# A change to a kernel

A Trainium2 kernel in Tile. Each change is traced through the code before it is run; then its result is given, and at the end why.

## The inputs

From the reference program:

~~~python
D_MODEL = 1024
BATCH = 1
SEQ = 2048
DEPTH = 1
CHUNK = 64
N_META = 16
D_CONV = D_MODEL // 2
N_SB_HEADS = 8
SB_HEAD_DIM = 64
D_SB = N_SB_HEADS * SB_HEAD_DIM
D_MIX = D_CONV + D_SB
CONV_WIDTH = 31
Q_BLOCK = 128
D_IN_PROJ = 3 * D_CONV + 4 * D_SB
RMS_EPS = 1e-6
LN_EPS = 1e-5
kernel_name = "hymba_conformer_stickbreaking_trunk"
_drawn_inputs = setup_inputs
def setup_inputs(seed: int = 0) -> dict:
    key = jax.random.key(seed)
    ks = jax.random.split(key, 12)
    f32 = jnp.float32
    nrm = lambda k, shape, s: jax.random.normal(k, shape, f32) * s
    return {
        "x": nrm(ks[0], (BATCH, SEQ, D_MODEL), 1.0),
        "meta_tokens": nrm(ks[1], (N_META, D_MODEL), 1.0),
        "pre_norm_g": 1.0 + nrm(ks[2], (DEPTH, D_MODEL), 0.02),
        "post_norm_g": 1.0 + nrm(ks[3], (DEPTH, D_MODEL), 0.02),
        "w_in": nrm(ks[4], (DEPTH, D_MODEL, D_IN_PROJ), D_MODEL ** -0.5),
        "conv_w": nrm(ks[5], (DEPTH, CONV_WIDTH, D_CONV), CONV_WIDTH ** -0.5),
        "conv_b": nrm(ks[6], (DEPTH, D_CONV), 0.02),
        "conv_ln_g": 1.0 + nrm(ks[7], (DEPTH, D_CONV), 0.02),
        "conv_ln_b": nrm(ks[8], (DEPTH, D_CONV), 0.02),
        "w_pw2": nrm(ks[9], (DEPTH, D_CONV, D_CONV), D_CONV ** -0.5),
        "b_pw2": nrm(ks[10], (DEPTH, D_CONV), 0.02),
        "w_out": nrm(ks[11], (DEPTH, D_MIX, D_MODEL), D_MIX ** -0.5),
    }
def setup_inputs(seed=0):
    import zlib
    import numpy as np
    out = dict(_drawn_inputs(seed))
    spreads = {}
    factors = {'post_norm_g': 4.248,
     'conv_b': 3.023,
     'conv_ln_g': 4.783,
     'conv_ln_b': 5.923,
     'b_pw2': 3.341}
    for name, (base, spread) in spreads.items():
        noise = np.random.default_rng([zlib.crc32(name.encode()), seed]).standard_normal(out[name].shape)
        drawn = base * np.exp(spread * noise) if base else spread * noise
        out[name] = __import__('jax').numpy.asarray(drawn.astype(out[name].dtype))
    for name, factor in factors.items():
        out[name] = (out[name] * factor).astype(out[name].dtype)
    return out
~~~

## The kernel

This version passes the check below. Parts that the changes do not touch are left out, as marked.

~~~python
from collections import deque
from contextlib import ExitStack
import numpy as np
import concourse.bass as bass
import concourse.tile as tile
from concourse import mybir
from concourse._compat import with_exitstack
from concourse.masks import make_identity
F32 = mybir.dt.float32
F32R = mybir.dt.float32r
BF16 = mybir.dt.bfloat16
AF = mybir.ActivationFunctionType
ALU = mybir.AluOpType
PSUM = bass.MemoryType.PSUM
DRAM = bass.MemoryType.DRAM
P = 128
D = 1024
KD = D // P
SEQ = 2048
NM = 16
TC = 512
NCH = SEQ // TC
NTB = TC // P
CC = 512
NJ = CC // P
NH = 8
HD = 64
CW = 31
HIST = CW - 1
NPROJ = 3584
OC = 256
MS = NM + 1
SCALE = HD ** -0.5
EV, WB, RAWS, PR, EHL = 6, 4, 2, 9, 4
APART = (), (), (2, 3), (1, 2, 3)
LAGS, LEAD = 1.5, 0.2
TAP, APART_TAP = 0.67, 1.25
EARLY = 6
LAG = 3
WINDOW = 10.0
BANKS = {"mm": 2, "T": 4, "av": 1, "cv": 1}
G_A, G_B, G_CG, G_Q, G_K, G_V, G_SG = (4 * i for i in range(7))
def slab_keys():
    for g in range(NPROJ // P):
        for k in range(0, KD, 4):
            yield "w_in", g * P, P, k
    for j in range(NJ):
        yield "w_pw2", j * P, P, 0
    for n in range(0, D, OC):
        for k in range(0, KD, 2):
            yield "w_out", n, OC, k
SHARES = (29.8, 172.7), (73.1, 217.8), (116.0, 217.8), (160.4, 138.3)
def extent(ap):
    return ap.offset, ap.offset + sum((n - 1) * abs(d) for d, n in list(ap.ap)[1:])
class Clock:
    def __init__(self):
        self.ready, self.used, self.free, self.rings, self.bufs = {}, {}, {}, {}, {}
        self.dma = 0.0
        self.soon = []
    def writers(self, ap, before=None):
        return [e for e in self.soon if e.touches(e.outs, ap) and (not before or e.n < before)]
    def readers(self, ap):
        return [e for e in self.soon if e.touches(e.ins, ap)]
    def at(self, ap, before=None):
        late = self.writers(ap, before)
        if late:
            return max(e.at() for e in late) + 1.5
        parts = self.ready.get(ap.name)
        if not parts:
            return 0.0
        lo, hi = extent(ap)
        hit = [t for o, t in parts.items() if lo <= o <= hi]
        return max(hit or parts.values())
    def take(self, tag, bufs, name):
        ring = self.rings.setdefault(tag, deque())
        self.bufs[tag] = bufs
        if len(ring) == bufs:
            self.free[name] = self.used.get(ring.popleft(), 0.0)
        ring.append(name)
    def oldest(self, tag, bufs):
        ring = self.rings.get(tag, ())
        return ring[0] if len(ring) == bufs else None
    def next_free(self, tag, n=1):
        ring = self.rings.get(tag, ())
        late = [0.0]
        for name in list(ring)[: max(0, n - (self.bufs.get(tag, n) - len(ring)))]:
            late.append(self.used.get(name, 0.0))
            late += [e.at() + 1.5 for e in self.soon if name in e.names]
        return max(late)
class Later:
    count = 0
    def __init__(self, clock, what, ins, outs, engine, date, room):
        self.clock, self.what, self.ins, self.outs = clock, what, ins, outs
        self.engine, self.date, self.room = engine, date, room
        Later.count += 1
        self.n = Later.count
        self.names = {getattr(a, "name", a) for a in (*ins, *outs)}
    @staticmethod
    def touches(mine, ap):
        for m in mine:
            if isinstance(m, str) or isinstance(ap, str):
                if m == ap:
                    return True
            elif m.name == ap.name:
                (a, b), (c, d) = extent(m), extent(ap)
                if a <= d and c <= b:
                    return True
        return False
    def at(self):
        t = max([self.date] + [self.clock.at(a, self.n) for a in self.ins])
        if self.room:
            t = max(t, self.clock.next_free(self.room))
        return t
class Engine:
    def __init__(self, clock, engine, cost, wait, run):
        self.clock, self.engine, self.cost, self.wait, self.run = clock, engine, cost, wait, run
        self.now = self.work = 0.0
        self.gap = None
    def __getattr__(self, name):
        call = getattr(self.engine, name)
        def issue(out, *args, **kw):
            c = self.clock
            outs = [out] + [kw[k] for k in ("accum_out",) if k in kw]
            ins = [a for a in (*args, *kw.values()) if hasattr(a, "ap")]
# ... lines 125 to 130 left out
            near = [a for a in ins if a.space != DRAM]
            when = max([c.at(a) for a in near] + [c.free.get(out.name, 0.0)]) + self.wait
            if self.gap:
                self.gap(when)
            n = max(int(np.prod(a.shape[1:])) for a in (out, *args) if hasattr(a, "shape"))
            busy, late = self.cost(name, n, kw)
            start = max(self.now, when)
            self.now = start + busy
            self.work += busy
            done = self.now + late
            if name == "dma_start":
                size = 4 * int(np.prod(out.shape))
                c.dma = max(c.dma, start + 1.6) + size / 370e3
                done = c.dma + 0.7
            for a in outs:
                c.ready.setdefault(a.name, {})[a.offset] = done
            for a in (*outs, *near):
                c.used[a.name] = max(c.used.get(a.name, 0.0), done)
            return call(out, *args, **kw)
        return issue
def pe_cost(name, n, kw):
    return max(4.5e-3 + n * 4.41e-4, 0.108 if n >= 64 else 0.06), 0.19
def dve_cost(name, n, kw):
    if "scan" in name:
        return 0.06 + 2.21e-3 * n, 0.085
    return (0.06 if name == "tensor_tensor" else 0.125) + 1.055e-3 * n, 0.085
def act_cost(name, n, kw):
    extra = sum(hasattr(kw.get(k), "ap") for k in ("scale", "bias")) * 0.08
    return 0.07 + 8.33e-4 * n + extra + (0.15 if "accum_out" in kw else 0.0), 0.1
def pool_cost(name, n, kw):
    if "dma" in name:
        return 0.575, 0.0
    if name == "tensor_tensor":
        return (0.52 if n <= 8 else 0.05 + 2.34e-3 * n), 0.06
    return 0.12 + 9e-4 * n, 0.06
def sp_cost(name, n, kw):
    return 0.42, 0.0
class Stream:
    def __init__(self, pieces, engine):
        self.pieces, self.engine, self.done = pieces, engine, 0.0
        self.need = next(pieces, None)
    def at(self):
        return self.need() if self.need else float("inf")
    def go(self):
        before = self.engine.work
        self.need = next(self.pieces, None)
        self.done += self.engine.work - before
@with_exitstack
def trunk(ctx: ExitStack, tc: tile.TileContext, x, meta, cpack, post_g, wpack, out):
    nc = tc.nc
    w_in, w_pw2, w_out = "w_in", "w_pw2", "w_out"
    clock = Clock()
    soon = clock.soon
    def run(e):
        if e in soon:
            soon.remove(e)
            e.what()
    def force(mark):
        for e in clock.writers(mark):
            run(e)
    def when(what, ins, outs=(), engine=None, date=0.0, tag=None):
        soon.append(Later(clock, what, ins, outs, engine, date, tag))
    pe = Engine(clock, nc.tensor, pe_cost, 0.15, run)
    dve = Engine(clock, nc.vector, dve_cost, 0.04, run)
    act = Engine(clock, nc.scalar, act_cost, 0.04, run)
    pool = Engine(clock, nc.gpsimd, pool_cost, 0.04, run)
    sp = Engine(clock, nc.sync, sp_cost, 0.0, run)
    def in_us(t, what, ins=(), outs=()):
        when(what, ins, outs, date=pe.now + t)
    slab_at = {key: wpack[i] for i, key in enumerate(slab_keys())}
    const = ctx.enter_context(tc.tile_pool(name="const", bufs=1))
    sb = ctx.enter_context(tc.tile_pool(name="sb", bufs=1))
    ps = ctx.enter_context(tc.tile_pool(name="ps", bufs=1, space=PSUM))
    dr = ctx.enter_context(tc.tile_pool(name="dr", bufs=1, space=DRAM))
    hold = set()
    def room(tag, bufs):
        while True:
            old = clock.oldest(tag, bufs)
            assert old not in hold, old
            late = [e for e in soon if old in e.names]
            if not late:
                return
            run(late[0])
    def T(tag, shape, bufs, dt=F32):
        room(tag, bufs)
        t = sb.tile(shape, dt, tag=tag, name=tag, bufs=bufs)
        clock.take(tag, bufs, t.name)
        return t
    def PT(tag, shape):
        bufs = BANKS[tag]
        room(tag, bufs)
        t = ps.tile(shape, F32, tag=tag, name=tag, bufs=bufs)
        clock.take(tag, bufs, t.name)
        return t
    def need(*aps, tag=None, given=None, evs=0):
        def at():
            if given and not given():
                return 1e6
            t = max([clock.at(a) for a in aps] + [0.0])
            if tag:
                t = max(t, clock.next_free(tag))
            if evs:
                t = max(t, clock.next_free("ev", evs) - 1.0)
            return t + 0.1
        return at
    ident = const.tile([P, P], F32, name="ident")
    make_identity(nc, ident)
    cp = const.tile([P, NJ * CW + KD + 4 * NJ], F32, name="cp")
    cw = cp[:, 0 : NJ * CW].rearrange("p (j w) -> p j w", w=CW)
    o = NJ * CW
    preg = cp[:, o : o + KD]
    o += KD
    convb = cp[:, o : o + NJ]
    lng = cp[:, o + NJ : o + 2 * NJ]
    lnb = cp[:, o + 2 * NJ : o + 3 * NJ]
    bpw = cp[:, o + 3 * NJ : o + 4 * NJ]
    nhalf = const.tile([P, 1], F32, name="nhalf")
    nc.gpsimd.memset(nhalf, -0.5)
    tri = const.tile([P, TC], F32, name="tri")
    nc.gpsimd.memset(tri, 0.0)
    one = nc.gpsimd.to_reg(1.0)
    nc.gpsimd.affine_select(
        tri[:, TC - P :], tri[:, TC - P :], pattern=[[-1, P]], compare_op=ALU.is_gt, fill=one,
        base=0, channel_multiplier=1,
    )
    vcol = [const.tile([P, NJ, NTB], F32, name=f"vcol{i}") for i in range(2)]
    zcol = const.tile([P, 1], F32, name="zcol")
    nc.gpsimd.memset(zcol, 0.0)
    vm = const.tile([P, 2, NJ, P], F32R, name="vm")
    km = const.tile([P, 2, NJ, 2 * NM], F32R, name="km")
    zt = const.tile([P, TC], F32, name="zt")
    cm = const.tile([P, NTB, NH, MS], F32, name="cm")
    sgm = const.tile([P, NTB, NH, MS], F32, name="sgm")
    ct = [const.tile([P, HIST + TC], F32, name=f"ct{j}") for j in range(NJ)]
    def clear():
        for j in range(NJ):
            nc.gpsimd.memset(ct[j][:, 0 : HIST - NM], 0.0)
        nc.gpsimd.memset(km.bitcast(F32), 0.0)
        nc.gpsimd.memset(vm.bitcast(F32), 0.0)
        nc.gpsimd.memset(cm, 0.0)
        nc.gpsimd.memset(sgm, 0.0)
    kscr = dr.tile([NH, 2, HD, NM + SEQ], F32, name="kscr")
    qscr = dr.tile([NJ, 2, P, NM + SEQ], F32, name="qscr")
    vscr = dr.tile([NJ, NM + SEQ, 2 * P], F32, name="vscr")
    sscr = dr.tile([NCH, NJ, P, TC], F32, name="sscr")
    gscr = dr.tile([NCH, NJ, P, TC], F32, name="gscr")
# ... lines 277 to 279 left out
    def step():
        for e in list(soon):
            if e in soon and e.at() <= pe.now + LEAD and (
                e.engine is None or e.engine.now <= pe.now + LAGS
            ):
                run(e)
        while taps and dve.now + TAP <= pe.now + LAGS:
            tap()
        while taps_apart and pool.now + APART_TAP <= pe.now + LAGS:
            tap_apart()
    def tap():
        if next(taps[0], None) is None:
            taps.popleft()
    def tap_apart():
        if next(taps_apart[0], None) is None:
            taps_apart.popleft()
    def fill_gap(when):
        dve.gap = None
        while taps and dve.now + TAP <= when:
            tap()
        dve.gap = fill_gap
    dve.gap = fill_gap
    def rstd_of(acc, n, eps, rows=P, cols=1):
        v = T("st1", [P, cols], 4)
        pool.tensor_scalar(v[:rows], acc[:rows], 1.0 / n, eps, op0=ALU.mult, op1=ALU.add)
        r = T("st2", [P, cols], 8)
        pool.tensor_tensor(
            r[:rows], v[:rows], nhalf[:rows].to_broadcast([rows, cols]), op=ALU.pow
        )
        return r
    def ev():
        return T("ev", [P, 1 + NM + TC], EV)[:, : NM + TC]
    def sumsq(t, rows=P):
        junk = T("ev", [P, D], EV, BF16)
        acc = T("st0", [P, 1], 4)
        act.activation(junk[:rows], t, AF.Square, accum_out=acc[:rows])
        return acc
    def split(y, hi, lo, eng=pool, then=None):
        def high():
            act.activation(hi, y, AF.Copy)
            when(low, [hi, y], [lo])
        def low():
            eng.tensor_tensor(lo, y, hi.bitcast(F32), op=ALU.subtract)
            if then:
                then()
        when(high, [y], [hi, lo])
    def finish_off(pieces):
        while True:
            try:
                next(pieces)
            except StopIteration as e:
                return e.value
    def specs():
        def cols(g):
            for j in range(NJ):
                yield w_in, (g + j) * P, P, 0, KD
        def proj_specs(c):
            for j in range(NJ):
                yield w_in, (G_B + j) * P, P, 0, KD
                yield w_in, (G_A + j) * P, P, 0, KD
            yield from cols(G_K)
            yield from cols(G_V)
            yield from cols(G_Q)
        def out_specs(k0, k1):
            for n in range(0, D, OC):
                yield w_out, n, OC, k0, k1
        def chunk(c):
            yield from cols(G_SG)
            if c > 0:
                yield from out_specs(0, KD)
            yield from cols(G_CG)
            for j in range(NJ):
                yield w_pw2, j * P, P, 0, NJ
            yield from proj_specs(c + 1) if c + 1 < NCH else out_specs(0, KD - 1)
# ... lines 354 to 363 left out
    wscr = dr.tile([len(again), P, 2, 4 * P], F32, name="wscr")
    place = {key: wscr[i] for i, key in enumerate(again)}
    order = []
    there = set()
    for turn, (w, n0, cols, ka, kb) in specs():
        step_k = 4 * P // cols
        for k0 in range(ka, kb, step_k):
            key = w, n0, cols, k0
            n = (min(k0 + step_k, kb) - k0) * cols
            kept, save = key in there, key not in there and key in place and turn > 0
            if save:
                there.add(key)
            order.append((key, n, kept, save))
    todo_w = deque(order)
    whole = [key for key, n, kept, save in order if not kept]
    at = {key: i for i, key in enumerate(slab_keys())}
    todo_raw = deque(zip(whole[::2], whole[1::2]))
    raws, ready, held, tags = deque(), deque(), [], deque()
    def load_raw():
        while todo_raw and len(raws) < RAWS:
            a, b = todo_raw.popleft()
            assert at[b] == at[a] + 1
            raw = T("wr", [P, 2, 4 * P], RAWS)
            sp.dma_start(raw, wpack[at[a] : at[a] + 2].rearrange("i p n -> p i n"))
            raws.append([raw, 0])
    def prepare(most=WB):
        while most and todo_w:
            if tags.count("w") < WB:
                tag, bufs = "w", WB
            elif not (raws or todo_raw) and tags.count("wr") < RAWS:
                tag, bufs = "wr", RAWS
            else:
                return
            tags.append(tag)
            most -= 1
            key, n, kept, save = todo_w.popleft()
            both = T(tag, [P, 2, 4 * P], bufs, F32R)[:, :, :n]
            if kept:
                sp.dma_start(both.bitcast(F32), place[key][:, :, :n])
            else:
                if not raws:
                    load_raw()
                raw, i = raws[0]
                def keep_it(key=key, both=both):
                    when(
                        lambda: pool.dma_start(place[key], both.bitcast(F32)), [both[:, 1]]
                    )
                split(raw[:, i], both[:, 0], both[:, 1], then=keep_it if save else None)
                raws[0][1] += 1
                if i:
                    raws.popleft()
                    in_us(2.0, load_raw)
            ready.append(
                (key, [both[:, i].rearrange("p (k n) -> p k n", n=key[2]) for i in range(2)])
            )
    def release():
        held.pop()
        tags.popleft()
        prepare()
    def weights(w, n0, cols=P, ka=0, kb=KD):
        parts = []
        for k0 in range(ka, kb, 4 * P // cols):
            if not ready:
                prepare()
            key, both = ready.popleft()
            held.append(key)
            assert key == (w, n0, cols, k0)
            parts.append(both)
        return parts
    def mm3(w, mh, ml, nk, n, last=True, given=None):
        pt = None
        for k0 in range(0, nk, 2):
            ks = range(k0, k0 + 2)
            if given:
                yield need(given=lambda: given(k0 + 1))
            yield need(
                *(t for k in ks for t in (*w[k // 4], mh(k), ml(k))),
                tag=None if pt is not None else "mm",
# ... lines 442 to 452 left out
    def segs(c, with_meta):
        if c == 0 and with_meta:
            h = (NM + TC) // 2
            return [(0, h), (h, h)]
        return [(NM, TC)]
    def new_u():
        u_now[:] = [T(n, [P, KD, NM + TC], 1, F32R) for n in ("uh", "ul")]
    def load_meta():
        m = T("q2", [P, D], 2)[:NM]
        sp.dma_start(m, meta)
        sp.dma_start(cp, cpack)
        return m
    def meta_norm(m):
        r = rstd_of(sumsq(m, NM), D, 1e-6, NM)
        dve.tensor_scalar(m, m, r[:NM], None, op0=ALU.mult)
    def meta_in(m):
        uh, ul = u_now
        yield need(m, tag="T")
# ... lines 471 to 481 left out
    def tok():
        return T("tok", [P, 2, D], 2)
    def load_in(c, half):
        t = tok()
        for b in range(2):
            t0 = c * TC + (2 * half + b) * P
            sp.dma_start(t[:, b], x[t0 : t0 + P, :])
            xs[c, 2 * half + b] = t[:, b]
        for b in range(2):
            norm_in(c, 2 * half + b)
    def norm_in(c, tb):
        t = xs[c, tb]
        def measure():
            acc = sumsq(t)
            when(lambda: rate(acc), [acc])
        def rate(acc):
            r = rstd_of(acc, D, 1e-6)
            when(lambda: scale(r), [r, t], [t])
        def scale(r):
            dve.tensor_scalar(t, t, r, None, op0=ALU.mult)
            keep["scaled", c, tb] = True
        when(measure, [t], tag="ev")
# ... lines 504 to 509 left out
        yield need(given=lambda: all(("scaled", c, tb) in keep for tb in range(NTB)))
# ... lines 511 to 523 left out
    def proj(c, g, evac, with_meta):
        yield need(given=lambda: ("turned", c) in keep and (c or "meta" in keep))
        w = weights(w_in, g * P)
        uh, ul = u_now
        for o, n in segs(c, with_meta):
            pt = yield from mm3(
                w, lambda k: uh[:, k, o : o + n], lambda k: ul[:, k, o : o + n], KD, n,
                o + n == NM + TC,
                (lambda k: k < keep["turned", c]) if keep["turned", c] < KD else None,
            )
            evac(pt, o, n)
# ... lines 535 to 538 left out
            def ev_qk(pt, o, n):
                if not hilo:
                    hilo.extend(T("ehl", [P, NM + TC], EHL, F32R) for _ in range(2))
                hi, lo = hilo
                act.activation(hi[:, o : o + n], pt, AF.Copy)
                dve.tensor_tensor(
                    lo[:, o : o + n], pt, hi[:, o : o + n].bitcast(F32), op=ALU.subtract
                )
# ... lines 547 to 568 left out
    def meta_scores(j, hi, lo):
        pt = PT("T", [P, TC])
        zp = pt[: 2 * NM]
        pe.matmul(zp, km[:, 0, j, :], hi[:, NM:], start=True, stop=False)
        pe.matmul(zp, km[:, 0, j, :], lo[:, NM:], start=False, stop=False)
        pe.matmul(zp, km[:, 1, j, :], hi[:, NM:], start=False, stop=True)
        act.activation(zt[2 * j * NM : 2 * (j + 1) * NM], zp, AF.Copy)
    def in_proj(c):
        base = HIST - NM
        for j in range(NJ):
            sgb = []
            def ev_b(pt, o, n):
                if not sgb:
                    sgb.append(T("ehl", [P, NM + TC], EHL))
                act.activation(sgb[0][:, o : o + n], pt, AF.Sigmoid)
            def ev_a(pt, o, n):
                if c > 0:
                    dve.tensor_copy(ct[j][:, 0:HIST], ct[j][:, TC : TC + HIST])
                dve.tensor_tensor(
                    ct[j][:, base + o : base + o + n], pt, sgb[0][:, o : o + n], op=ALU.mult
                )
            yield from proj(c, G_B + j, ev_b, True)
            yield from proj(c, G_A + j, ev_a, True)
            if j in APART[c]:
                taps_apart.append(conv_apart(c, j))
            else:
                taps.append(conv(c, j))
        yield from qk_proj(c, G_K, kscr, True)
        yield from values(c)
        yield from qk_proj(c, G_Q, qscr, False)
    def values(c):
        for j in range(NJ):
            vts = []
            def ev_v(pt, o, n):
                if not vts:
                    vt = T("ev", [P, 1 + NM + TC], EV)
                    vts.append(vt)
                    if c == 0:
                        pool.memset(vt[:, 0:1], 0.0)
                    else:
                        pool.tensor_copy(
                            vt[:, NM : NM + 1], vcol[(c - 1) % 2][:, j, NTB - 1 :]
                        )
                act.activation(vts[0][:, 1 + o : 1 + o + n], pt, AF.Copy)
            yield from proj(c, G_V + j, ev_v, True)
            def differences(vt, j):
                o = 0 if c == 0 else NM
                dv = T("ev", [P, 1 + NM + TC], EV)[:, : NM + TC]
                pool.tensor_tensor(
                    dv[:, o:], vt[:, o : NM + TC], vt[:, o + 1 :], op=ALU.subtract
                )
                pool.tensor_copy(vcol[c % 2][:, j], vt[:, NM + P :: P])
                when(lambda: turn(dv, j, P, NM, NTB), [dv], ["v"], tag="T")
                if c == 0:
                    when(lambda: turn(dv, j, NM, 0, 1), [dv], ["v"], tag="T")
            def turn(dv, j, rows, t0, nb):
                pt = PT("T", [P, NTB, P])[:rows, :nb]
                for b in range(nb):
                    pe.transpose(pt[:, b], dv[:, t0 + b * rows : t0 + (b + 1) * rows], ident)
                for b in range(0, nb, 2):
                    n = min(2, nb - b)
                    part = T("mixs", [P, 2, 4, HD], 8, F32R)[:rows, 0:n]
                    hi, lo = part[:, :, 0::3, :], part[:, :, 1:3, :]
                    d = pt[:, b : b + n].rearrange("p b (h d) -> p b h d", d=HD)
                    act.activation(hi, d, AF.Copy)
                    dve.tensor_tensor(lo, d, hi.bitcast(F32), op=ALU.subtract)
                    row = c * TC + t0 + b * rows
                    when(
                        lambda row=row, n=n, part=part: sp.dma_start(
                            vscr[j, row : row + n * rows, :].rearrange(
                                "(b p) d -> p b d", p=rows
                            ),
                            part.rearrange("p b k d -> p b (k d)").bitcast(F32),
# ... lines 642 to 647 left out
    def meta_k():
        force("k")
        for e in range(2):
            rows = slice(e * HD, (e + 1) * HD)
            for i in range(2):
                sp.dma_start(
                    km[rows, i, :, e * NM : (e + 1) * NM].bitcast(F32),
                    kscr[e::2, i, :, 0:NM].rearrange("j d s -> d j s"),
                )
    def meta_v():
        force("v")
        for h in range(NH):
            e, j = h % 2, h // 2
            rows = slice(e * HD, (e + 1) * HD)
            for i in range(2):
                blk = (0 if i == 0 else 1) if e == 0 else (3 if i == 0 else 2)
                sp.dma_start(
                    vm[h * NM : (h + 1) * NM, i, j, rows].bitcast(F32),
                    vscr[j, 0:NM, blk * HD : (blk + 1) * HD],
                )
    def sb_gate(c):
        for j in range(NJ):
            def ev_g(pt, o, n):
                sg = ev()[:, :TC]
                act.activation(sg, pt, AF.Sigmoid)
                dve.tensor_tensor(sg, pt, sg, op=ALU.mult)
                when(lambda j=j: sp.dma_start(gscr[c, j], sg), [sg], ["g"])
            yield from proj(c, G_SG + j, ev_g, False)
    parts = []
    keep = {("z", -1): True}
    def conv(c, j):
        acc = T("acc", [P, TC], 4)
        run = PT("cv", [P, TC])
        dve.tensor_scalar(
            run, ct[j][:, 0:TC], cw[:, j, 0:1], convb[:, j : j + 1], op0=ALU.mult, op1=ALU.add
        )
        for w in range(1, CW):
            yield True
            dve.scalar_tensor_tensor(
                acc if w == CW - 1 else run,
# ... lines 688 to 690 left out
    def conv_apart(c, j):
        acc = T("acc", [P, TC], 4)
        def product(w):
            pd = T("pd", [P, TC], 2)
            act.activation(pd, ct[j][:, w : w + TC], AF.Copy, scale=cw[:, j, w : w + 1])
            return pd
# ... lines 697 to 700 left out
        for w in range(1, CW):
            yield True
            this, pd = pd, w + 1 < CW and product(w + 1)
            pool.tensor_tensor(acc, acc, this, op=ALU.add)
        accs[c][j] = acc
    def conv_norm(c, accs, sw, xh):
        scaled = []
        def summed():
            if len(accs) == NJ:
                return pe.now
            return max(dve.now, pool.now, pe.now) + 2.0 if taps or taps_apart else 1e6
        yield summed
        while taps:
# ... lines 714 to 716 left out
        def scale(tb, mv):
            r = rstd_of(mv[:, 1:2], 1, 1e-5)
            def times():
                dve.tensor_scalar(xh[tb], xh[tb], r, None, op0=ALU.mult)
                scaled.append(tb)
            when(times, [xh[tb], r], [xh[tb]])
        for tb in range(NTB):
            yield need(*(accs[j][:, tb * P : (tb + 1) * P] for j in range(NJ)), tag="T")
            pt = PT("T", [P, CC])
            for j in range(NJ):
                pe.transpose(
# ... lines 728 to 734 left out
            when(lambda tb=tb, mv=mv: scale(tb, mv), [mv])
        yield need(given=lambda: len(scaled) == NTB)
        for j in range(NJ):
            yield need(*xh, tag="T", evs=1)
            pt = PT("T", [P, TC])
            for tb in range(NTB):
                pe.transpose(
                    pt[:, tb * P : (tb + 1) * P], xh[tb][:, j * P : (j + 1) * P], ident
                )
            g, b = lng[:, j : j + 1], lnb[:, j : j + 1]
            sg, y = ev()[:, :TC], accs[j]
            act.activation(sg, pt, AF.Sigmoid, scale=g, bias=b)
            act.activation(y, pt, AF.Identity, scale=g, bias=b)
            hi = T("mixs", [P, TC], 8, F32R)
            lo = T("mixs", [P, TC], 8, F32R)
            def swish(y, sg, hi, lo):
                dve.tensor_tensor(y, y, sg, op=ALU.mult)
                split(y, hi, lo)
            when(lambda a=(y, sg, hi, lo): swish(*a), [y, sg], [hi, lo])
            sw.append((hi, lo))
    def conv_gate(c, gates):
        for j in range(NJ):
            def ev_g(pt, o, n):
                act.activation(gates[j], pt, AF.Sigmoid)
                dve.tensor_tensor(gates[j], pt, gates[j], op=ALU.mult)
            yield from proj(c, G_CG + j, ev_g, False)
        keep["gates", c] = True
    def conv_out(c, sw, gates, mixc):
        yield need(given=lambda: len(sw) == NJ)
        for j in range(NJ):
            w = weights(w_pw2, j * P, P, 0, NJ)
            pt = yield from mm3(w, lambda k: sw[k][0], lambda k: sw[k][1], NJ, TC)
            y = gates[j] if j < NJ - 1 else ev()[:, :TC]
            dve.scalar_tensor_tensor(
                y, pt, bpw[:, j : j + 1], gates[j], op0=ALU.add, op1=ALU.mult
            )
            hi = T("mixc", [P, TC], 8, F32R)
            lo = T("mixc", [P, TC], 8, F32R)
            split(y, hi, lo)
            mixc.append((hi, lo))
        keep["conv", c] = True
    def load_q(c, h):
        force("q")
        q2 = T("q2", [P, 2, TC], 2, F32R)
        rows = slice(h % 2 * HD, (h % 2 + 1) * HD)
        for half in range(2):
            sp.dma_start(
                q2[half * HD : (half + 1) * HD].bitcast(F32),
                qscr[h // 2, :, rows, NM + c * TC : NM + (c + 1) * TC].rearrange("i p s -> p i s"),
            )
        return dict(q2=q2, prev=[None] * NTB)
    def load_k(h, kc):
        force("k")
        s0 = NM + kc * TC
        kk = T("kk", [P, TC], 2, F32R)
        sp.dma_start(
            kk.bitcast(F32), kscr[h, :, :, s0 : s0 + TC].rearrange("l d s -> (l d) s")
        )
        return kk
    def load_first(c, force=False):
        if ("first", c) not in keep and (force or (("q", c) in keep and ("z", c - 1) in keep)):
            keep["first", c] = load_q(c, 0), load_k(0, c)
    def attention(c, mixs):
        heads = {}
        def load_v(h, kc):
            if kc == c:
                force("v")
            s0, e = NM + kc * TC, h % 2
            vk = T("vk", [P, NTB, P], 2, F32R)
            sp.dma_start(
                vk.bitcast(F32),
                vscr[h // 2, s0 : s0 + TC, e * P : (e + 1) * P].rearrange(
                    "(b p) d -> p b d", p=P
                ),
            )
            return vk
        def weigh(u, r):
            h, kc, diag, kk = u["h"], u["kc"], u["diag"], u["kk"]
            hd = heads[h]
            prev = hd["prev"]
            wd = P * (r + 1) if diag else TC
            wz = max(wd, 256)
            z = PT("T", [P, TC])
            for i in range(2):
                pe.matmul(
                    z[:, :wz], hd["q2"][:, i, r * P : (r + 1) * P], kk[:, :wz],
                    start=(i == 0), stop=(i == 1),
                )
            act.activation(z[:, :wd], z[:, :wd], AF.Sigmoid, scale=-SCALE)
            pr = T("pr", [P, TC], PR)
            dve.tensor_tensor_scan(
                pr[:, :wd][:, ::-1], z[:, :wd][:, ::-1],
                tri[:, TC - wd :][:, ::-1] if diag else zcol.to_broadcast([P, TC]),
                1.0 if diag else prev[r][:, 0:1],
                op0=ALU.mult, op1=ALU.max,
            )
            prev[r] = pr
            u["a"].append(pr)
            if kc == 0:
                when(
                    lambda: pool.tensor_copy(cm[:, r, h, NM : NM + 1], pr[:, 0:1]), [pr], [cm]
                )
        def flip(u, b):
            r0 = b if u["diag"] else 0
            pt = PT("T", [P, TC])
            for r in range(r0, NTB):
                pe.transpose(
                    pt[:, r * P : (r + 1) * P], u["a"][r][:, b * P : (b + 1) * P], ident
                )
            ah = T("ah", [P, TC], 3, F32R)
            act.activation(ah[:, r0 * P :], pt[:, r0 * P :], AF.Copy)
            al = T("al", [P, TC], 3, F32R)
            dve.tensor_tensor(
                al[:, r0 * P :], pt[:, r0 * P :], ah[:, r0 * P :].bitcast(F32), op=ALU.subtract
            )
            u["at"].append((ah, al))
        def gather(u, b):
            r0 = b if u["diag"] else 0
            ah, al = u["at"][b]
            if u["diag"] and b == 0:
                heads[u["h"]]["av"] = PT("av", [P, TC])
            av = heads[u["h"]]["av"]
            first = u["diag"] and b == 0
            last = u["kc"] == 0 and b == NTB - 1
            v = u["vk"][:, b, :]
            pe.matmul(av[:, r0 * P :], v, ah[:, r0 * P :], start=first, stop=False)
            pe.matmul(av[:, r0 * P :], v, al[:, r0 * P :], start=False, stop=last)
            if last:
                finish(u["h"])
        def needs_of(u, b):
            first = u["diag"] and b == 0
            late = c == NCH - 1 and u["h"] >= EARLY and u["kc"] == 0 and b == NTB - 1
            return need(
                *u["at"][b], u["vk"], tag="av" if first else None,
                evs=2 if u["kc"] == 0 and b == NTB - 1 and not late else 0,
                given=(lambda: "s" in keep) if late else None,
            )
        def finish(h):
            m = (h % 2) * HD
            l = HD - m
            av = heads[h]["av"]
            if c == NCH - 1 and h >= EARLY:
                tmp = keep["s"]
                act.activation(tmp[m : m + HD], av[l : l + HD], AF.Copy)
                dve.tensor_tensor(
                    tmp[m : m + HD], av[m : m + HD], tmp[m : m + HD], op=ALU.add
                )
            else:
                tmp, oth = (T("ev", [P, 1 + NM + TC], EV)[m : m + HD, :TC] for _ in range(2))
                act.activation(tmp, av[l : l + HD], AF.Copy)
                act.activation(oth, av[m : m + HD], AF.Copy)
                def total():
                    pool.tensor_tensor(tmp, tmp, oth, op=ALU.add)
                    pool.dma_start(sscr[c, h // 2, m : m + HD], tmp)
                    keep["total", c, h] = True
                when(total, [tmp, oth], [tmp, "s"])
            del heads[h]
        order = [(h, kc) for h in range(NH) for kc in range(c, -1, -1)]
        load_first(c, True)
        heads[0], kk = keep["first", c]
        done = None
        flips = deque()
        pend = []
        fin = None
        for i in range(len(order) + 1):
            u = None
            if i < len(order):
                h, kc = order[i]
                u = dict(h=h, kc=kc, diag=kc == c, kk=kk, a=[], at=[])
                if i + 1 < len(order):
                    if order[i + 1][0] != h:
                        heads[h + 1] = load_q(c, h + 1)
                    kk = load_k(*order[i + 1])
            for b in range(NTB if u else len(flips)):
                if b == 1 and not u and c == NCH - 1:
                    fin = meta_keys(c, EARLY, NH, mixs)
                    next(fin)
                if u:
                    yield need(heads[u["h"]]["q2"], u["kk"], tag="T")
                    weigh(u, b)
                if len(pend) >= LAG:
                    yield needs_of(*pend[0])
                    gather(*pend.pop(0))
                if u and b == NTB - 1:
                    u["vk"] = load_v(u["h"], u["kc"])
                if flips and (b or not u or flips[0][0] is not done):
                    f = flips.popleft()
                    yield need(*f[0]["a"], tag="T")
                    flip(*f)
                    pend.append(f)
            if u:
                flips.extend((u, b) for b in range(NTB))
            if i == len(order) - 1:
                keep["z", c] = True
                load_first(c + 1)
            if i == 1:
                force(zt)
                yield need(zt, tag="T")
                pt = PT("T", [P, NTB, NH, NM])
                for r in range(NTB):
                    pe.transpose(
                        pt[:, r].rearrange("p h s -> p (h s)"), zt[:, r * P : (r + 1) * P], ident
                    )
                dve.tensor_copy(sgm[:, :, :, 0:NM], pt)
                pool.memset(sgm[:, :, :, NM:], 0.0)
                if c == 0:
                    in_us(15.0, meta_v, outs=[vm])
            done = u
        for p in pend:
            yield needs_of(*p)
            gather(*p)
        if fin:
            yield from fin
    def meta_keys(c, h0, h1, mixs):
        hs = slice(h0, h1)
        part = h1 - h0 < NH
        if h0 == 0:
            yield need(
                given=lambda: all(("total", c, h) in keep for h in range(h1))
                and (c < NCH - 1 or ("conv", c) in keep)
            )
        force("v")
        bm = ev()[:, :TC].rearrange("p (b h s) -> p b h s", b=NTB, h=NH)
        hold.add(bm.name)
        if part:
            pool.memset(bm, 0.0)
        zm = sgm[:, :, hs, 0:NM]
        act.activation(zm, zm, AF.Sigmoid, scale=-SCALE)
        for r in range(NTB):
            fl = lambda t: t[:, r, hs].rearrange("p h s -> p (h s)")[:, ::-1]
            dve.tensor_tensor_scan(
                fl(sgm), fl(sgm), fl(cm), 0.0, op0=ALU.mult, op1=ALU.max
            )
        when(lambda: pool.tensor_copy(bm[:, :, hs], zm), [sgm], [bm])
        given = {}
        force("s")
        force("g")
        def bring(j):
            sp.dma_start(given[j][1], sscr[c, j])
            sp.dma_start(given[j][0], gscr[c, j])
            when(lambda: rest(j), [given[j][1], vcol[c % 2]], [given[j][1]])
        def rest(j):
            sr = given[j][1]
            s4 = sr.rearrange("p (b t) -> p b t", t=P)
            pool.tensor_tensor(
                s4, s4, vcol[c % 2][:, j].unsqueeze(2).to_broadcast([P, NTB, P]), op=ALU.add
            )
        def fetch(j):
            given[j] = [ev()[:, :TC] for _ in range(2)]
            hold.update(t.name for t in given[j])
            bring(j)
        js = range(h0 // 2, h1 // 2)
        if not part:
            both = [tok().rearrange("p j (i t) -> p j i t", i=2) for _ in range(2)]
            for j in js:
                given[j] = [both[j // 2][:, j % 2, i] for i in range(2)]
                in_us(0.8 * j, lambda j=j: bring(j), outs=[given[j][1]])
        elif not h0:
            fetch(0)
        yield need(bm, tag="T")
        if part and h0:
            given[NJ - 1] = keep["gate"], keep["s"]
            rest(NJ - 1)
        hold.remove(bm.name)
        pt = PT("T", [P, TC])
        for r in range(NTB):
            pe.transpose(
                pt[:, r * P : (r + 1) * P], bm[:, r].rearrange("p h s -> p (h s)"), ident
            )
        if part:
            ah = T("ehl", [P, TC], EHL, F32R)
            al = T("ehl", [P, TC], EHL, F32R)
        else:
            ah = T("ah", [P, TC], 3, F32R)
            al = T("al", [P, TC], 3, F32R)
        act.activation(ah, pt, AF.Copy)
        dve.tensor_tensor(al, pt, ah.bitcast(F32), op=ALU.subtract)
        for j in js:
            if j + 1 in js and j + 1 not in given:
                fetch(j + 1)
            gt, sr = given[j]
            yield need(ah, al, vm, sr, gt, tag="T")
            pj = PT("T", [P, TC])
            pe.matmul(pj, vm[:, 0, j, :], ah, start=True, stop=False)
            pe.matmul(pj, vm[:, 0, j, :], al, start=False, stop=False)
            pe.matmul(pj, vm[:, 1, j, :], ah, start=False, stop=True)
            hold.difference_update((sr.name, gt.name))
            dve.tensor_tensor(sr, pj, sr, op=ALU.add)
# ... lines 1023 to 1027 left out
            mixs.append((hi, lo))
    def out_products(w, mix, ks, half, whole=True):
        bank = None
        for i, k in enumerate(ks):
            wh, wl = (t[:, i % 2, :] for t in w[i // 2])
            if i % 2 == 0:
                nxt = [m for kk in ks[i : i + 2] for m in mix[kk]]
                yield need(wh, wl, *nxt, tag=None if bank is not None else "mm")
            if bank is None:
                bank = PT("mm", [P, 2, OC])
            for b in range(2):
                tb = 2 * half + b
                mh, ml = (t[:, tb * P : (tb + 1) * P] for t in mix[k])
                o = bank[:, b, :]
                pe.matmul(o, mh, wh, start=(i == 0 and b == 0), stop=False)
                pe.matmul(o, mh, wl, start=False, stop=False)
                pe.matmul(o, ml, wh, start=False, stop=(whole and i == len(ks) - 1 and b == 1))
            if half and (i % 2 or i == len(ks) - 1):
                release()
        return bank
    def out_part(y, c):
        yield need(given=lambda: len(mixs[c]) >= NJ - 1)
        mix = mixc[c] + mixs[c]
        for n in range(0, D, OC):
            last = n == D - OC
            w = weights(w_out, n, OC, 0, KD - 1)
            for i in range(2):
                part = out_products(w, mix, range(KD - 1), i, not last)
                if last and i == 1:
                    keep["rest"] = part
# ... lines 1058 to 1063 left out
    def out_last(y, mh, ml):
        def products(o, tb, wh, wl, start, stop):
            h, l = (t[:, tb * P : (tb + 1) * P] for t in (mh, ml))
            pe.matmul(o, h, wh, start=start, stop=False)
            pe.matmul(o, h, wl, start=False, stop=False)
            pe.matmul(o, l, wh, start=False, stop=stop)
        def square(src, acc):
            junk = T("ev", [P, TC], EV, BF16)[:, : src.shape[1]]
            act.activation(junk, src, AF.Square, accum_out=acc)
        pg = keep["pg"]
        edge = TC + OC
        def pair(i):
# ... lines 1076 to 1078 left out
            for b in range(2):
                o = PT("T", [P, TC])
                products(o, 2 * i + b, *w0, True, True)
                os[b].append(o)
                o = PT("T", [P, OC])
                products(o, 2 * i + b, *(t[:, 0:OC] for t in w1), True, True)
                os[b].append(o)
                if b == 0:
                    for e in range(2):
                        o = keep["o"][:, e]
                        products(o, 2 * i + e, *(t[:, OC:] for t in w1), False, e == 1)
                os[b].append(keep["o"][:, b])
            for b in range(2):
# ... lines 1092 to 1108 left out
            for b in range(2):
                tb = 2 * i + b
                for h in range(2):
                    xr, cols = keep["x"][:, 2 * tb + h], slice(h * TC, (h + 1) * TC)
                    dve.scalar_tensor_tensor(
                        xr, y[i][:, b, cols], rs[b], xr, op0=ALU.mult, op1=ALU.add
                    )
                    t0 = (NCH - 1) * TC + tb * P
                    sp.dma_start(out[t0 : t0 + P, cols], xr)
        pair(0)
        keep["o"] = finish_off(keep["rest"])
        pair(1)
    def out_proj(c, mixc, mixs):
        yield need(given=lambda: len(mixs) == NJ)
        mix = mixc + mixs
        y = [tok() for _ in range(2)]
        sq = T("sq", [P, NTB, D // OC], 2)
        for qn in range(D // OC):
            w = weights(w_out, qn * OC, OC)
            cols = slice(qn * OC, (qn + 1) * OC)
            for i in range(2):
                b = yield from out_products(w, mix, range(KD), i)
                t = y[i][:, :, cols]
                for tb in range(2):
                    junk = T("ev", [P, OC], EV, BF16)
                    act.activation(
                        junk, b[:, tb], AF.Square,
# ... lines 1136 to 1148 left out
        def place(n):
            i, tb = pieces[n]
            return y[tb // 2][:, tb % 2, i * 512 : i * 512 + 512]
        def fetch(n):
            i, tb = pieces[n]
            t = ev()[:, :512]
            t0 = c * TC + tb * P
            sp.dma_start(t, x[t0 : t0 + P, i * 512 : i * 512 + 512])
            when(lambda: add(n, t), [t, rates[0], place(n)], [place(n)], engine=dve)
        def rate():
            ss = T("ss", [P, NTB], 2)
            dve.tensor_reduce(ss, sq, axis=mybir.AxisListType.X, op=ALU.add)
            rates.append(rstd_of(ss, D, 1e-6, P, NTB))
            fetch(0)
            fetch(1)
# ... lines 1164 to 1178 left out
    def chain(*gens):
        for g in gens:
            yield from g
    def either(first, second):
        a, b = Stream(first, pe), Stream(second, pe)
        while a.need or b.need:
            yield lambda: min(a.at(), b.at())
            (b if b.at() <= max(pe.now, a.at()) else a).go()
    def move():
        if taps:
            tap()
        elif taps_apart:
            tap_apart()
        else:
            run(min(soon, key=lambda e: e.at()))
# ... lines 1194 to 1231 left out
        parts.append([tok() for _ in range(2)])
# ... lines 1233 to 1290 left out
def kernel(**inputs):
# ... lines 1292 to 1316 left out
    aps = {
        n: nc.dram_tensor(n, a.shape, F32, kind="ExternalInput").ap() for n, a in arrays.items()
    }
    out = nc.dram_tensor("out", (SEQ, D), F32, kind="ExternalOutput").ap()
# ... lines 1321 to 1325 left out
~~~

## The check

Each version is built for the chip and then run in the instruction-level simulator with its race detector on. The run must end, and the outputs must be finite and agree with the reference within bounds. A version can fail by a data race, a semaphore race, a deadlock, NaN or inf, wrong values, a read of memory that it has not written, or a refusal by the build. The simulator fills memory that was never written with NaN and refuses most reads of bytes that still belong to an earlier tile. Tile gives a tile its slot at its first write; tiles of one tag take their slots in the order in which the code first writes them, while other ready work may be reordered; a deadlock over slots is found when the kernel is built.

## Change 1, to the kernel above

~~~diff
--- before.py
+++ after.py
@@ -31,7 +31,7 @@
 OC = 256
 MS = NM + 1
 SCALE = HD ** -0.5
-EV, WB, RAWS, PR, EHL = 6, 4, 2, 9, 4
+EV, WB, RAWS, PR, EHL = 5, 4, 2, 8, 4
 APART = (), (), (2, 3), (1, 2, 3)
 LAGS, LEAD = 1.5, 0.2
 TAP, APART_TAP = 0.67, 1.25
@@ -222,13 +222,13 @@
         t = ps.tile(shape, F32, tag=tag, name=tag, bufs=bufs)
         clock.take(tag, bufs, t.name)
         return t
-    def need(*aps, tag=None, given=None, evs=0):
+    def need(*aps, tag=None, n=1, given=None, evs=0):
         def at():
             if given and not given():
                 return 1e6
             t = max([clock.at(a) for a in aps] + [0.0])
             if tag:
-                t = max(t, clock.next_free(tag))
+                t = max(t, clock.next_free(tag, n))
             if evs:
                 t = max(t, clock.next_free("ev", evs) - 1.0)
             return t + 0.1
@@ -786,10 +786,11 @@
     def load_k(h, kc):
         force("k")
         s0 = NM + kc * TC
-        kk = T("kk", [P, TC], 2, F32R)
+        kk = T("kk", [P, 2, TC], 2, F32R)
         sp.dma_start(
-            kk.bitcast(F32), kscr[h, :, :, s0 : s0 + TC].rearrange("l d s -> (l d) s")
+            kk[:, 0].bitcast(F32), kscr[h, :, :, s0 : s0 + TC].rearrange("l d s -> (l d) s")
         )
+        sp.dma_start(kk[HD:, 1].bitcast(F32), kscr[h, 0, :, s0 : s0 + TC])
         return kk
     def load_first(c, force=False):
         if ("first", c) not in keep and (force or (("q", c) in keep and ("z", c - 1) in keep)):
@@ -808,18 +809,29 @@
                 ),
             )
             return vk
-        def weigh(u, r):
-            h, kc, diag, kk = u["h"], u["kc"], u["diag"], u["kk"]
-            hd = heads[h]
-            prev = hd["prev"]
-            wd = P * (r + 1) if diag else TC
-            wz = max(wd, 256)
-            z = PT("T", [P, TC])
-            for i in range(2):
+        def scores(u, r0):
+            q2, kk = heads[u["h"]]["q2"], u["kk"]
+            out = []
+            for r in (r0, r0 + 1):
+                wd = P * (r + 1) if u["diag"] else TC
+                wz = max(wd, 256)
+                z = PT("T", [P, TC])
                 pe.matmul(
-                    z[:, :wz], hd["q2"][:, i, r * P : (r + 1) * P], kk[:, :wz],
-                    start=(i == 0), stop=(i == 1),
-                )
+                    z[:, :wz], q2[:, 0, r * P : (r + 1) * P], kk[:, 0, :wz],
+                    start=True, stop=False,
+                )
+                out.append((z, wd, wz))
+            for e, (z, wd, wz) in enumerate(out):
+                rows, r = slice(e * HD, (e + 1) * HD), r0 + e
+                pe.matmul(
+                    z[:, :wz], q2[rows, 1, r * P : (r + 1) * P], kk[rows, e, :wz],
+                    start=False, stop=True,
+                )
+            for e, (z, wd, wz) in enumerate(out):
+                weigh(u, r0 + e, z, wd)
+        def weigh(u, r, z, wd):
+            h, kc, diag = u["h"], u["kc"], u["diag"]
+            prev = heads[h]["prev"]
             act.activation(z[:, :wd], z[:, :wd], AF.Sigmoid, scale=-SCALE)
             pr = T("pr", [P, TC], PR)
             dve.tensor_tensor_scan(
@@ -909,9 +921,6 @@
                 if b == 1 and not u and c == NCH - 1:
                     fin = meta_keys(c, EARLY, NH, mixs)
                     next(fin)
-                if u:
-                    yield need(heads[u["h"]]["q2"], u["kk"], tag="T")
-                    weigh(u, b)
                 if len(pend) >= LAG:
                     yield needs_of(*pend[0])
                     gather(*pend.pop(0))
@@ -922,6 +931,9 @@
                     yield need(*f[0]["a"], tag="T")
                     flip(*f)
                     pend.append(f)
+                if u and b % 2 == 0:
+                    yield need(heads[u["h"]]["q2"], u["kk"], tag="T", n=2)
+                    scores(u, b)
             if u:
                 flips.extend((u, b) for b in range(NTB))
             if i == len(order) - 1:
~~~

### Trace

1. Hunks in order.
 - Constants: `EV` 6→5, `PR` 9→8. Tags "ev" and "pr" lose a slot each.
 - `need`: new keyword `n`, passed to `clock.next_free(tag, n)`.
 - `load_k`: tag "kk" grows to `[P, 2, TC]`, and a second DMA fills `kk[HD:, 1]` from `kscr[h, 0]`.
 - `scores` and `weigh`: two "T" banks per call. The low-q product is now K=64 on rows `e*HD:(e+1)*HD`.
 - Loop: the `weigh` call at the top of each b is removed.
 - Loop: `scores(u, b)` is called at even b, after gather, `load_v` and flip.

2. Space. The change in "kk" is 2 slots × 512 × 4 = +4096 bytes per partition. "pr" gives back 2048. "ev" is sized by `1 + NM + TC` = 529 floats = 2116 bytes (the bf16 `[P, D]` junk is 2048), so it gives back at least 2116. The sum is 4096 − 2048 − 2116 = −68 bytes, with padding only adding to what "ev" returns. The footprint does not grow, so no space refusal arises here.

3. Who writes what `scores` reads? The first product reads `q2[:, 0, ...]` and `kk[:, 0, :wz]`. `kk[:, 0]` is written over all 128 partitions by the first DMA: K high in 0–63, K low in 64–127. The second product for e=0 reads `kk[0:64, 0]`, which is K high. For e=1 it reads `kk[64:128, 1]`, written by `sp.dma_start(kk[HD:, 1]..., kscr[h, 0, :, s0 : s0 + TC])`, also K high: 64 partitions × 512 on both sides. `kk[0:64, 1]` is never written; is it read? `kk[rows, e, :wz]` with e=1 has rows 64–127 only, so no NaN enters. `q2` is loaded in both halves by `for half in range(2)`, so `q2[rows, 1]` holds q low in either half.

4. Values. Formerly z = qh·(kh+kl) + ql·(kh+kl). Now z = qh·(kh+kl) + ql·kh. The lost term is ql·kl, a product of two rounding remainders. `meta_scores` already drops the same term with its three products. Is index 0 of `kscr` the high part? `meta_scores` pairs `km[:, 0]` with both `hi` and `lo`, and `km[:, 1]` with `hi` only, and `meta_k` fills `km[.., i]` from `kscr[.., i]`. Index 0 is the high part, so the error stays negligible.

5. Operand legality. Both operands of the K=64 matmul start at partition 0 or at 64, matching each other, and the Trainium skill gives 0/32/64/96 as row-tile starts. Output is all 128 partitions from 0, wz between 256 and 512, one 2 KiB bank. Accumulation: `start=True` on z for r0 clears its own bank; z for r0+1 is another live "T" tile, hence another bank. Each second product covers the same columns 0:wz and adds.

6. Can two row tiles write one bank at once? PE order is z0 full, z1 full, z0 on rows 0–63, z1 on rows 64–127. The half products may overlap, but they go to different banks. The z1 half product shares array rows 64–127 with the z1 full product, and the skill states that matmuls start and complete in program order. Only different row tiles into one bank are the stated hazard, and here no two disjoint row tiles share one. ACT then reads z0 after its last matmul through the tracked dependence, and z1's writes are in another bank.

7. "T" slots: 4 banks. A call first writes z0, then z1, in allocation order. Each waits for a slot freed by an earlier tile, whose readers precede in code: flip's `act` and `dve` follow its transposes at once. z0's sigmoid comes after z1's matmuls, but z1 does not need z0 freed. There is no cycle. `next_free("T", 2)` affects timing estimates: `list(ring)[:max(0, 2 - (4 - len))]` takes the two oldest on a full ring.

8. "pr" with 8 slots. i=0: u0 takes slots 0–3; no flips. i=1, b=0: `flips[0][0] is done`, so no flip; scores take 4, 5. b=1: flip(u0,0). b=2: flip(u0,1), then slots 6, 7. b=3: flip(u0,2). i=2, b=0: the head of `flips` is (u0,3), not `done`, so flip(u0,3) is issued, and only then scores(u2,0) reuse slots 0, 1. All flips of u0 that read them have been issued. Where u2 is not diagonal, its scans read `prev[r]` = u1's tiles in slots 4–7, still live. b=2 reuses 2, 3.
 The pattern repeats in the middle. At i=len(order), `range(len(flips))` = 5 trips flush everything before the next chunk. With the old placement before the flip, the ninth slot was needed; the moved call removes that need. The deferred `cm` copy names pr, so `room` runs it before reuse.

9. Removed `weigh` position: which orders went with it? flip(u_prev, b) needs `u["a"]` of an earlier unit, complete by then. `load_v` at b=3 does not depend on scores. `kk` for i+1 reuses the slot of i−1, whose reads were issued in trip i−1. `q2` of h+1 replaces that of h−1, which is likewise finished. `load_first(c + 1)` comes after the last unit's scores. All of these orders survive.

10. `extent` and the clock with a 3-D kk: `list(ap.ap)[1:]` handles any rank, and `q2` was already 3-D. These are estimates; Tile makes the semaphores.

11. "ev" with 5 slots. `room` asserts `old not in hold`. Could a held tile become oldest? Part case, h0=0, taken alone: bm, g0, s0 are held, then bm is released, then `fetch(1)` adds g1, s1: ring of 5, full. After j=0, g0 and s0 leave `hold`; `fetch(2)` evicts bm and g0. Held then: g1, s1, g2, s2, with s0 oldest and free. The ring just suffices. Would another stream allocate between? h0=0 waits for all totals below 6 and for `("conv", c)`, and in the last chunk `finish` for h ≥ `EARLY` uses `keep["s"]` rather than "ev".
 The second `meta_keys` at h0=6 takes one bm, evicting an older tile; whether s0 or g1 is then free depends on the interleaving. Where `keep["gate"]` and `keep["s"]` are allocated is left out.

12. Full case: only bm is held, and 5 further "ev" allocations before its release would trip the assert (formerly 6). bm waits for a sigmoid, four short scans and a copy, while values, gates and conv_norm take one or two "ev" tiles per several-microsecond piece. `finish` takes two, and its `total` is run by `room` when needed. A trip looks unlikely, though left-out lines keep it open.

13. Unheld "ev" tiles: `vt` in chunk 0 spans two segments, with one mm3 between. Five other allocations in that span are not seen. The gate tile's store is a pending entry naming it, which `room` runs first.

14. Weighing: no printed line yields a certain fault. The riskiest new access is `kk[rows, e, :wz]` with e=1, closed by the second DMA into `kk[HD:, 1]`. The slot cut in "pr" is closed by placing flip before `scores`. The residual doubt is the hold assertion or slot order with five "ev" slots, which would stop the build. The forecast is a pass.

Verdict before the run: it passes the check (chance of passing: 77 in 100).

### Result

The version passed the check.

## Why change 1 passed

A near version deadlocked:

~~~text
DeadlockException: Deadlock detected!
Tile ah_1958 (needed by I-1959, InstActivation from kernel.py::149) is waiting for a slot of tag 'ah' (without tag= or offset=, a tile's tag is its name) of pool 'sb' (bufs=3); all of that tag's slots are held by ah_1796, ah_1866, ah_1885.
Tile T_2025 (needed by I-2026, InstMatmult from kernel.py::149) is waiting for a slot of tag 'T' (without tag= or offset=, a tile's tag is its name) of pool 'ps' (bufs=4); all of that tag's slots are held by T_1956, T_1962, T_2001, T_2023.
[cut]
~~~

From that version to this one:

~~~diff
--- before.py
+++ after.py
@@ -922,13 +922,4 @@
                     fin = meta_keys(c, EARLY, NH, mixs)
                     next(fin)
-                if u:
-                    if flips and flips[0][0] is not done:
-                        f = flips.popleft()
-                        yield need(*f[0]["a"], tag="T")
-                        flip(*f)
-                        pend.append(f)
-                    if b % 2 == 0:
-                        yield need(heads[u["h"]]["q2"], u["kk"], tag="T", n=2)
-                        scores(u, b)
                 if len(pend) >= LAG:
                     yield needs_of(*pend[0])
@@ -936,9 +927,12 @@
                 if u and b == NTB - 1:
                     u["vk"] = load_v(u["h"], u["kc"])
-                if flips and (b or not u):
+                if flips and (b or not u or flips[0][0] is not done):
                     f = flips.popleft()
                     yield need(*f[0]["a"], tag="T")
                     flip(*f)
                     pend.append(f)
+                if u and b % 2 == 0:
+                    yield need(heads[u["h"]]["q2"], u["kk"], tag="T", n=2)
+                    scores(u, b)
             if u:
                 flips.extend((u, b) for b in range(NTB))
~~~

The loop order is the delicate place. `"ah"` has 3 slots and `LAG = 3`, so in steady state `pend` enters a trip holding three flipped pairs, all three slots. The passing loop runs `if len(pend) >= LAG:` with its `gather` before any flip. `pend` therefore falls to two, and the PE matmuls that free the oldest `ah` come before the next flip and before `scores`.

The near version flipped at the top of the trip when `flips[0][0] is not done`, then called `scores`, and only then gathered. The fourth `ah` needed a slot that only that later gather could free. The message shows it: `ah_1958` waits while three `ah` tiles hold the tag, and `T_2025`, needed by a matmul, waits on four held `T` tiles. Likely `T_1956` is the flip's bank, unread because its ACT copy is the blocked I-1959. `T_2023` and `T_2025` are likely the two banks of the `scores` call that follows, whose sigmoids come after I-2026 in the code. The message does not say what holds `T_1962` and `T_2001`. The gather comes after that blocked matmul in the code.

The rule comes from the code (slot counts and issue order) and the message; that Tile did not move the gather ahead of the blocked matmul is inferred from the deadlock. Keeping that flip ahead of `scores`, under `(b or not u or flips[0][0] is not done)`, also lets eight `pr` slots suffice.

The trace in hindsight. The forecast was right. Step 8 recounts correctly: eight `pr` slots and a last flip before their reuse. The trace never counted the `ah` ring against `LAG`, which is where the near version broke. Step 7 closed the `T` slots without the ACT copy's wait for an `ah` slot; its conclusion still holds, because gather comes before flip. 

Steps 11 to 13 rest partly on left-out lines: the callers of `meta_keys`, the source of `keep["gate"]` and `keep["s"]`, and other users of `ev`. The pass settles those doubts for this build: no hold assertion fired and five `ev` slots sufficed. The row-tile timing in step 6 is not run on a chip.

To carry over. When a software-pipelined loop is reordered, count the tiles still pending for every tag at each new allocation, and check that the instruction freeing the oldest slot is issued before the instructions that would queue behind its wait.
